# A change to a kernel

A Trainium2 kernel in Tile. Each change is traced through the code before it is run; then its result is given, and at the end why.

## The inputs

From the reference program:

~~~python
D_MODEL = 1024
BATCH = 1
SEQ = 1024
DEPTH = 1
D_MIX = D_MODEL
GDN_HEADS = 4
GDN_HEAD_DIM = 128
GDN_WIDTH = GDN_HEADS * GDN_HEAD_DIM
POOL_WINDOWS = (2, 4, 8, 16)
POOL_GROUPS = len(POOL_WINDOWS)
POOL_WIDTH = D_MIX - GDN_WIDTH
POOL_GROUP_DIM = POOL_WIDTH // POOL_GROUPS
CONV_K = 4
CHUNK = 64
D_FF = ((8 * D_MODEL // 3 + 255) // 256) * 256
D_IN = 4 * GDN_WIDTH + 2 * GDN_HEADS + POOL_WIDTH
N_MOD = 9
EPS = 1e-6
kernel_name = "hybrid_gdn_pool_macaron_adaln"
_drawn_inputs = setup_inputs
def setup_inputs(seed: int = 0) -> dict:
    key = jax.random.key(seed)
    ks = jax.random.split(key, 24)
    f32 = jnp.float32
    L, D = DEPTH, D_MODEL
    def nrm(k, shape, scale):
        return jax.random.normal(k, shape, f32) * scale
    def gain(k, shape):
        return 1.0 + 0.02 * jax.random.normal(k, shape, f32)
    dt = jnp.exp(jax.random.uniform(ks[11], (L, GDN_HEADS), f32, np.log(1e-3), np.log(1e-1)))
    return {
        "x": nrm(ks[0], (BATCH, SEQ, D), 1.0),
        "c": nrm(ks[1], (BATCH, D), 1.0),
        "w_ada": nrm(ks[2], (L, D, N_MOD * D), 0.5 * D ** -0.5),
        "b_ada": nrm(ks[3], (L, N_MOD * D), 0.01),
        "norm_ffn1": gain(ks[4], (L, D)),
        "ffn1_gate": nrm(ks[5], (L, D, D_FF), D ** -0.5),
        "ffn1_up": nrm(ks[6], (L, D, D_FF), D ** -0.5),
        "ffn1_down": nrm(ks[7], (L, D_FF, D), D_FF ** -0.5),
        "norm_mix": gain(ks[8], (L, D)),
        "w_in": nrm(ks[9], (L, D, D_IN), D ** -0.5),
        "conv_w": nrm(ks[10], (L, CONV_K, 3 * GDN_WIDTH), CONV_K ** -0.5),
        "a_log": jnp.log(jax.random.uniform(ks[12], (L, GDN_HEADS), f32, 1.0, 16.0)),
        "dt_bias": dt + jnp.log(-jnp.expm1(-dt)),
        "gdn_norm": gain(ks[13], (L, GDN_HEAD_DIM)),
        "pool_w": nrm(ks[14], (L, POOL_GROUPS, POOL_GROUP_DIM, POOL_GROUP_DIM), POOL_GROUP_DIM ** -0.5),
        "pool_scale": gain(ks[15], (L, POOL_WIDTH)),
        "w_out": nrm(ks[16], (L, D_MIX, D), D_MIX ** -0.5),
        "norm_ffn2": gain(ks[17], (L, D)),
        "ffn2_gate": nrm(ks[18], (L, D, D_FF), D ** -0.5),
        "ffn2_up": nrm(ks[19], (L, D, D_FF), D ** -0.5),
        "ffn2_down": nrm(ks[20], (L, D_FF, D), D_FF ** -0.5),
        "final_norm": gain(ks[21], (D,)),
    }
def setup_inputs(seed=0):
    import zlib
    import numpy as np
    out = dict(_drawn_inputs(seed))
    spreads = {}
    factors = {'b_ada': 5.518,
     'norm_ffn1': 8.0,
     'norm_mix': 8.0,
     'a_log': 2.745,
     'gdn_norm': 38.744,
     'pool_scale': 28.714,
     'norm_ffn2': 40.699,
     'final_norm': 7.84}
    for name, (base, spread) in spreads.items():
        noise = np.random.default_rng([zlib.crc32(name.encode()), seed]).standard_normal(out[name].shape)
        drawn = base * np.exp(spread * noise) if base else spread * noise
        out[name] = __import__('jax').numpy.asarray(drawn.astype(out[name].dtype))
    for name, factor in factors.items():
        out[name] = (out[name] * factor).astype(out[name].dtype)
    return out
~~~

## The kernel

This version passes the check below.

~~~python
from contextlib import ExitStack
import concourse.bass as bass
import concourse.tile as tile
from concourse import mybir
from concourse._compat import with_exitstack
from concourse.masks import make_identity
F32 = mybir.dt.float32
F32R = mybir.dt.float32r
AF = mybir.ActivationFunctionType
ALU = mybir.AluOpType
AX = mybir.AxisListType
P = 128
D = 1024
T = 1024
HT = 512
KT = D // P
DFF = 2816
NH = 4
NBH = 4
EPS = 1e-6
GROUPS = [(0, 4), (4, 4), (8, 4), (12, 4), (16, 3), (19, 3)]
WINDOWS = (2, 4, 8, 16)
@with_exitstack
def hybrid_layer_kernel(
    ctx: ExitStack,
    tc: tile.TileContext,
    x, c, w_ada, b_ada, norm_ffn1, ffn1_gate, ffn1_up, ffn1_down, norm_mix, w_in, conv_w,
    a_log, dt_bias, gdn_norm, pool_w, pool_scale, w_out, norm_ffn2, ffn2_gate, ffn2_up,
    ffn2_down, final_norm, out,
):
    nc = tc.nc
    V, S, G, PE = nc.vector, nc.scalar, nc.gpsimd, nc.tensor
    uid = [0]
    def nm(s):
        uid[0] += 1
        return f"{s}_{uid[0]}"
    const = ctx.enter_context(tc.tile_pool(name="const", bufs=1))
    apool = ctx.enter_context(tc.tile_pool(name="apool", bufs=1))
    hpool = ctx.enter_context(tc.tile_pool(name="hpool", bufs=1))
    gpool = ctx.enter_context(tc.tile_pool(name="gpool", bufs=1))
    rawp = ctx.enter_context(tc.tile_pool(name="rawp", bufs=4))
    splitp = ctx.enter_context(tc.tile_pool(name="splitp", bufs=6))
    work = ctx.enter_context(tc.tile_pool(name="work", bufs=2))
    small = ctx.enter_context(tc.tile_pool(name="small", bufs=4))
    psum = ctx.enter_context(tc.tile_pool(name="psum", bufs=2, space=bass.MemoryType.PSUM))
    dram = ctx.enter_context(tc.tile_pool(name="dram", bufs=1, space=bass.MemoryType.DRAM))
    def bank(tag="mm"):
        bufs = {"mm": 2, "aux": 3, "rec": 1, "po": 2}[tag]
        return psum.tile([P, HT], F32, tag=tag, bufs=bufs, name=nm(tag))
    def pm():
        return work.tile([P, HT], F32, tag="pm", bufs=4, name=nm("pm"))
    def cvt(n=HT):
        return work.tile([P, n], F32, tag="cv", bufs=4, padded_shape=[P, 528], name=nm("cv"))
    def gtile(i, dt=F32):
        return gpool.tile([P, HT], dt, tag=f"G{i}", name=nm(f"G{i}"))
    def atile(i):
        return apool.tile([P, HT], F32, tag=f"A{i}", name=nm(f"A{i}"))
    def htile(k, h):
        return hpool.tile([P, 2, HT], F32R, tag=f"H{k}_{h}", name=nm(f"H{k}_{h}"))
    def cst(shape, name):
        return const.tile(shape, F32, tag=name, name=name)
    ident = cst([P, P], "ident")
    make_identity(nc, ident)
    ones = cst([P, P], "ones")
    G.memset(ones, 1.0)
    mgt = cst([P, P], "mgt")
    G.affine_select(out=mgt, in_=ones, pattern=[[-1, P]], compare_op=ALU.is_gt, fill=0.0, base=0, channel_multiplier=1)
    mle = cst([P, P], "mle")
    G.affine_select(out=mle, in_=ones, pattern=[[1, P]], compare_op=ALU.is_ge, fill=0.0, base=0, channel_multiplier=-1)
    LEVELS = [16, 32, 64]
    lmask = cst([P, 3, P], "lmask")
    V.memset(lmask, 0.0)
    for i, s in enumerate(LEVELS):
        nb = P // (2 * s)
        v = lmask[:, i].rearrange("p (b two s) -> p b two s", two=2, s=s)[:, :, 0, :]
        o = ones.rearrange("p (b two s) -> p b two s", two=2, s=s)[:, :, 0, :]
        G.affine_select(out=v, in_=o, pattern=[[-2 * s, nb], [0, s]], compare_op=ALU.is_ge, fill=0.0, base=-s, channel_multiplier=1)
        G.affine_select(out=v, in_=v, pattern=[[2 * s, nb], [0, s]], compare_op=ALU.is_ge, fill=0.0, base=2 * s - 1, channel_multiplier=-1)
    ratio = cst([P, 4, 16], "ratio")
    V.memset(ratio, 1.0)
    for g, w in enumerate(WINDOWS):
        for t in range(w - 1):
            V.memset(ratio[:, g, t : t + 1], float(w) / (t + 1))
    epsc = cst([P, 1], "epsc")
    V.memset(epsc, EPS)
    neghalf = cst([P, 8], "neghalf")
    V.memset(neghalf, -0.5)
    crow = gtile(0)[0:8, 0:P]
    nc.sync.dma_start(out=crow, in_=c.rearrange("a (k p) -> (a k) p", p=P))
    xs = {}
    xv = x.rearrange("a (n p) d -> p (a n) d", p=P)
    A = {}
    def load_x(h):
        for n in range(4):
            if h == 0:
                t = hpool.tile([P, D], F32, tag=f"H{n}_1", name=nm("x"))
                nc.sync.dma_start(out=t, in_=xv[:, n])
                xs[h, n] = (t[:, 0:HT], t[:, HT:D])
            else:
                t = (gtile(8 + 2 * n), gtile(9 + 2 * n))
                for b in range(2):
                    nc.sync.dma_start(out=t[b], in_=xv[:, 4 + n, b * HT : (b + 1) * HT])
                xs[h, n] = t
    load_x(0)
    rows = gtile(2)[:, 0:P]
    rows2 = gtile(3)[0:48, 0:P]
    for lo, hi, v in ((0, 72, b_ada), (72, 80, norm_ffn1), (80, 88, norm_mix), (88, 96, norm_ffn2), (96, 100, pool_scale)):
        nc.gpsimd.dma_start(out=rows[lo:hi], in_=v.rearrange("a (k p) -> (a k) p", p=P))
    nc.gpsimd.dma_start(out=rows[100:101], in_=gdn_norm)
    nc.gpsimd.dma_start(out=rows2, in_=conv_w.rearrange("a j (k p) -> (a j k) p", p=P))
    cols = cst([P, 101], "cols")
    ccols = cst([P, 48], "ccols")
    cs = cst([P, 8], "cs")
    ps = bank("po")
    PE.transpose(ps[:, 0:8], crow, ident[0:8, 0:8])
    S.activation(cs, ps[:, 0:8], AF.Silu)
    ps = bank("po")
    PE.transpose(ps[:, 0:101], rows[0:101, :], ident[0:101, 0:101])
    PE.transpose(ps[:, 128:176], rows2, ident[0:48, 0:48])
    V.tensor_copy(cols, ps[:, 0:101])
    V.tensor_copy(ccols, ps[:, 128:176])
    def transpose_x(h):
        ss = small.tile([P, 2, 4], F32, tag="xss", bufs=2, name=nm("xss"))
        for n in range(4):
            for b in range(2):
                junk = cvt()
                if h == 0:
                    V.tensor_tensor_reduce(out=junk, in0=xs[h, n][b], in1=xs[h, n][b], scale=1.0, scalar=0.0, op0=ALU.mult, op1=ALU.add, accum_out=ss[:, b, n : n + 1])
                else:
                    S.activation(junk, xs[h, n][b], AF.Square, accum_out=ss[:, b, n : n + 1])
        rx = small.tile([P, 4], F32, tag="rx", bufs=2, name=nm("rx"))
        V.tensor_tensor(rx, ss[:, 0], ss[:, 1], op=ALU.add)
        S.activation(rx, rx, AF.Sqrt, bias=epsc, scale=1.0 / D)
        V.reciprocal(rx, rx)
        diag = cvt()
        for n in range(4):
            V.tensor_scalar(diag[:, n * P : (n + 1) * P], ident, rx[:, n : n + 1], None, op0=ALU.mult)
        for d in range(KT):
            ps = bank("aux")
            for n in range(4):
                PE.transpose(ps[:, n * P : (n + 1) * P], xs[h, n][d // 4][:, (d % 4) * P : (d % 4 + 1) * P], ident)
            A[d, h] = atile(d + 8 * h)
            S.copy(A[d, h], ps)
        ps = bank("aux")
        PE.matmul(ps, lhsT=ones, rhs=diag, start=True, stop=True)
        R = work.tile([P, HT], F32, tag="U", bufs=4, name=nm("R"))
        S.copy(R, ps)
        return R
    mod = [cst([P, 8], f"mod{j}") for j in range(9)]
    acol = [cst([P, 8], f"acol{i}") for i in range(3)]
    wav = w_ada.rearrange("a (k p) m -> p (a k) m", p=P)
    def ada_quarter(q):
        acc = work.tile([P, 2, 256], F32, tag="U", bufs=4, name=nm("ada"))
        tiles = []
        for i in range(4):
            t = hpool.tile([P, 2, 2, 256], F32, tag=f"H{4 + i}_0", name=nm("adah"))
            for k in range(2):
                nc.sync.dma_start(out=t[:, k], in_=w_ada.rearrange("a (k p) (j m) -> p (a k) j m", p=P, m=D)[:, 2 * i + k, 0:2, q * 256 : (q + 1) * 256])
            tiles.append(t)
        for k in range(KT):
            raw = tiles[k // 2][:, k % 2]
            if k == 0:
                V.tensor_scalar(acc, raw, cs[:, 0:1], None, op0=ALU.mult)
            else:
                V.scalar_tensor_tensor(acc, raw, cs[:, k : k + 1], acc, op0=ALU.mult, op1=ALU.add)
        ps = bank("aux")
        for j in range(2):
            for i in range(2):
                PE.transpose(ps[:, (2 * j + i) * P : (2 * j + i + 1) * P], acc[:, j, i * P : (i + 1) * P], ident)
        red = small.tile([P, 4], F32, tag="red", name=nm("red"))
        V.tensor_reduce(red, ps.rearrange("p (m k) -> p m k", k=P), axis=AX.X, op=ALU.add)
        for j in range(2):
            sl = slice(q * 2, q * 2 + 2)
            V.tensor_tensor(mod[j][:, sl], red[:, 2 * j : 2 * j + 2], cols[:, j * 8 + q * 2 : j * 8 + q * 2 + 2], op=ALU.add)
        V.scalar_tensor_tensor(acol[0][:, sl], mod[1][:, sl], 1.0, cols[:, 72 + q * 2 : 74 + q * 2], op0=ALU.add, op1=ALU.mult)
    def ada_chunk(j, ch):
        m0 = j * D + ch * 512
        acc = work.tile([P, HT], F32, tag="U", bufs=4, name=nm("ada"))
        for k in range(KT):
            raw = rawp.tile([P, HT], F32, tag="raw", name=nm("adaw"))
            nc.sync.dma_start(out=raw, in_=wav[:, k, m0 : m0 + 512])
            if k == 0:
                V.tensor_scalar(acc, raw, cs[:, 0:1], None, op0=ALU.mult)
            else:
                V.scalar_tensor_tensor(acc, raw, cs[:, k : k + 1], acc, op0=ALU.mult, op1=ALU.add)
        ps = bank("aux")
        for i in range(4):
            PE.transpose(ps[:, i * P : (i + 1) * P], acc[:, i * P : (i + 1) * P], ident)
        red = small.tile([P, 4], F32, tag="red", name=nm("red"))
        V.tensor_reduce(red, ps.rearrange("p (m k) -> p m k", k=P), axis=AX.X, op=ALU.add)
        V.tensor_tensor(mod[j][:, ch * 4 : ch * 4 + 4], red, cols[:, j * 8 + ch * 4 : j * 8 + ch * 4 + 4], op=ALU.add)
    fg = [cst([P, 8], f"fg{i}") for i in range(2)]
    def make_acol(i, ch):
        sl = slice(ch * 4, ch * 4 + 4)
        V.scalar_tensor_tensor(acol[i][:, sl], mod[3 * i + 1][:, sl], 1.0, cols[:, 72 + 8 * i + ch * 4 : 76 + 8 * i + ch * 4], op0=ALU.add, op1=ALU.mult)
    def wunit(src):
        n = src.shape[1]
        raw = rawp.tile([P, 4, P], F32, tag="raw", name=nm("raw"))
        nc.sync.dma_start(out=raw[:, :n], in_=src)
        ws = splitp.tile([P, 2, 4, P], F32R, tag="split", name=nm("split"))
        S.copy(ws[:, 0, :n], raw[:, :n])
        V.tensor_tensor(ws[:, 1, :n], raw[:, :n], ws[:, 0, :n].bitcast(F32), op=ALU.subtract)
        return ws
    def wcol(w, j, off=0):
        v = w.rearrange("a (k p) f -> p (a k) f", p=P)
        return [wunit(v[:, 4 * u : 4 * u + 4, off + j * P : off + (j + 1) * P]) for u in range(2)]
    def mm3(ps, ws, j, mv, first, last):
        PE.matmul(ps, lhsT=ws[:, 0, j], rhs=mv[0], start=first, stop=False)
        PE.matmul(ps, lhsT=ws[:, 0, j], rhs=mv[1], start=False, stop=False)
        PE.matmul(ps, lhsT=ws[:, 1, j], rhs=mv[0], start=False, stop=last)
    def hi_lo(dst, src):
        S.copy(dst[0], src)
        V.tensor_tensor(dst[1], src, dst[0].bitcast(F32), op=ALU.subtract)
    H = {}
    def norm_scale(acc):
        ps = bank("aux")
        PE.matmul(ps, lhsT=ones, rhs=acc, start=True, stop=True)
        R = work.tile([P, HT], F32, tag="U", bufs=4, name=nm("R"))
        S.activation(R, ps, AF.Sqrt, bias=epsc, scale=1.0 / D)
        V.reciprocal(R, R)
        return R
    def modulate(h, R, i, src, ks=range(KT)):
        for k in ks:
            xn = pm()
            a, b = acol[i][:, k : k + 1], mod[3 * i][:, k : k + 1]
            V.scalar_tensor_tensor(xn, src[k, h], a, R, op0=ALU.mult, op1=ALU.mult)
            ht = htile(k, h)
            H[k, h] = ht
            S.activation(ht[:, 0], xn, AF.Identity, bias=b)
            V.scalar_tensor_tensor(ht[:, 1], xn, b, ht[:, 0].bitcast(F32), op0=ALU.add, op1=ALU.subtract)
    def sq_add(acc, src, first):
        if first:
            S.activation(acc, src, AF.Square)
        else:
            sq = cvt()
            S.activation(sq, src, AF.Square)
            G.tensor_tensor(acc, acc, sq, op=ALU.add)
    def new_acc():
        return work.tile([P, HT], F32, tag="U", bufs=4, name=nm("acc"))
    def proj(ps, units, h):
        for k in range(KT):
            mm3(ps, units[k // 4], k % 4, (H[k, h][:, 0], H[k, h][:, 1]), k == 0, k == KT - 1)
    def ffn(wg, wu, wd, gate, hooks, after_half, kt_outer=False):
        wdv = wd.rearrange("a (f p) d -> p (a f) d", p=P)
        def silu(ps):
            s = cvt()
            S.activation(s, ps, AF.Silu)
            return s
        def glu(i, h, ps, s):
            g32 = pm()
            V.tensor_tensor(g32, ps, s, op=ALU.mult)
            gts[i, h] = (gtile(4 * i + 2 * h, F32R), gtile(4 * i + 2 * h + 1, F32R))
            hi_lo(gts[i, h], g32)
        for gi, (f0, nf) in enumerate(GROUPS):
            gts = {}
            i0 = 0
            if gi == 0 and kt_outer:
                for f in range(2):
                    for h in range(2):
                        glu(f, h, pss[f, 1, h], silu(pss[f, 0, h]))
                i0 = 2
            elif gi == 0:
                ug, uu, ug1 = wcol(wg, f0), wcol(wu, f0), wcol(wg, f0 + 1)
                s = {}
                for h in range(2):
                    for i, u in ((0, ug), (None, uu), (1, ug1)):
                        ps = bank()
                        proj(ps, u, h)
                        if i is None:
                            glu(0, h, ps, s[0, h])
                        else:
                            s[i, h] = silu(ps)
                uu1 = wcol(wu, f0 + 1)
                for h in range(2):
                    ps = bank()
                    proj(ps, uu1, h)
                    glu(1, h, ps, s[1, h])
                i0 = 2
            for i in range(i0, nf):
                for hk in hooks.get(f0 + i, ()):
                    hk()
                ug, uu = wcol(wg, f0 + i), wcol(wu, f0 + i)
                s = []
                for h in range(2):
                    ps = bank()
                    proj(ps, ug, h)
                    s.append(silu(ps))
                for h in range(2):
                    ps = bank()
                    proj(ps, uu, h)
                    glu(i, h, ps, s[h])
            last = gi == len(GROUPS) - 1
            def down(u, d, h):
                ps = bank()
                for i in range(nf):
                    mm3(ps, u, i, gts[i, h], i == 0, i == nf - 1)
                V.scalar_tensor_tensor(A[d, h], ps, gate[:, d : d + 1], A[d, h], op0=ALU.mult, op1=ALU.add)
            if not last:
                for d in range(KT):
                    u = wunit(wdv[:, f0 : f0 + nf, d * P : (d + 1) * P])
                    for h in range(2):
                        down(u, d, h)
            else:
                for h in range(2):
                    st = after_half[0](h)
                    for d in range(KT):
                        u = wunit(wdv[:, f0 : f0 + nf, d * P : (d + 1) * P])
                        down(u, d, h)
                        after_half[1](h, d, st)
                    after_half[2](h, st)
    def make_fg(i, j):
        V.tensor_scalar(fg[i], mod[j], 0.5, None, op0=ALU.mult)
    def w0_units(u):
        return [[wunit(w.rearrange("a (k p) f -> p (a k) f", p=P)[:, 4 * u : 4 * u + 4, f * P : (f + 1) * P]) for w in (ffn1_gate, ffn1_up)] for f in range(2)]
    def first_mm(h, ks):
        for k in ks:
            for f in range(2):
                for m in range(2):
                    mm3(pss[f, m, h], w0[f][m], k % 4, (H[k, h][:, 0], H[k, h][:, 1]), k == 0, k == KT - 1)
    pss = {(f, m, 0): bank("po" if f else "mm") for f in range(2) for m in range(2)}
    R0 = transpose_x(0)
    ada_quarter(0)
    w0 = w0_units(0)
    modulate(0, R0, 0, A, range(0, 2))
    first_mm(0, range(0, 2))
    ada_quarter(1)
    modulate(0, R0, 0, A, range(2, 4))
    load_x(1)
    first_mm(0, range(2, 4))
    R1 = transpose_x(1)
    modulate(1, R1, 0, A, range(0, 4))
    ada_quarter(2)
    ada_quarter(3)
    for f in range(2):
        for m in range(2):
            pss[f, m, 1] = bank("rec" if f + m == 2 else "aux")
    first_mm(1, range(0, 4))
    w0 = w0_units(1)
    modulate(0, R0, 0, A, range(4, 8))
    first_mm(0, range(4, 8))
    modulate(1, R1, 0, A, range(4, 8))
    first_mm(1, range(4, 8))
    hooks1 = {}
    seq = [(j, ch) for j in (2, 4, 3, 5, 7, 6, 8) for ch in range(2)]
    for i, (j, ch) in enumerate(seq):
        hooks1[2 + i] = [lambda j=j, ch=ch: ada_chunk(j, ch)]
    hooks1[3].append(lambda: make_fg(0, 2))
    hooks1[8] += [lambda: make_acol(1, 0), lambda: make_acol(1, 1)]
    hooks1[14] += [lambda: make_acol(2, 0), lambda: make_acol(2, 1)]
    hooks1[15].append(lambda: make_fg(1, 8))
    park = {}
    def mid1(h, d, acc):
        sq_add(acc, A[d, h], d == 0)
        park[d, h] = dram.tile([P, HT], F32, tag=f"park{d}_{h}", name=nm("park"))
        G.dma_start(out=park[d, h], in_=A[d, h])
    def end1(i):
        def f(h, acc):
            modulate(h, norm_scale(acc), i, A)
        return f
    ffn(
        ffn1_gate, ffn1_up, ffn1_down, fg[0],
        hooks1,
        (lambda h: new_acc(), mid1, end1(1)), kt_outer=True,
    )
    wba = cst([P, KT, 8], "wba")
    nc.sync.dma_start(out=wba, in_=w_in.rearrange("a (k p) f -> p (a k) f", p=P)[:, :, 2048:2056])
    wbs = const.tile([P, KT, 16], F32R, tag="wbs", name="wbs")
    S.copy(wbs[:, :, 0:8], wba)
    V.tensor_tensor(wbs[:, :, 8:16], wba, wbs[:, :, 0:8].bitcast(F32), op=ALU.subtract)
    dtb = cst([P, 4], "dtb")
    nc.sync.dma_start(out=dtb, in_=dt_bias.partition_broadcast(P).rearrange("p a h -> p (a h)"))
    alg = cst([P, 4], "alg")
    nc.sync.dma_start(out=alg, in_=a_log.partition_broadcast(P).rearrange("p a h -> p (a h)"))
    pw = cst([P, 4, P], "pw")
    nc.sync.dma_start(out=pw, in_=pool_w.rearrange("a g i o -> i (a g) o"))
    bas = {}
    def proj_ba(h):
        ps = bank()
        for k in range(KT):
            PE.matmul(ps[0:16], lhsT=wbs[:, k], rhs=H[k, h][:, 0], start=(k == 0), stop=False)
            PE.matmul(ps[0:16], lhsT=wbs[:, k], rhs=H[k, h][:, 1], start=False, stop=(k == KT - 1))
        bas[h] = gtile(14 + h)
        S.copy(bas[h][0:16], ps[0:16])
    beta = cst([P, NH, 8], "beta")
    gg = cst([P, NH, 8], "gg")
    ex = cst([P, 3, NH, 8], "ex")
    def gates():
        ps = bank("aux")
        for n in range(8):
            PE.transpose(ps[:, n * 16 : n * 16 + 16], bas[n // 4][0:16, (n % 4) * P : (n % 4 + 1) * P], ident[0:16, 0:16])
        gt = pm()
        off = [192]
        sb = gt[:, 0:128].rearrange("p (n j) -> p n j", j=16)
        V.tensor_copy(sb, ps[:, 0:128].rearrange("p (n j) -> p n j", j=16))
        bt = gt[:, 128:192].rearrange("p (n j) -> p n j", j=8)
        V.tensor_tensor(bt, sb[:, :, 0:8], sb[:, :, 8:16], op=ALU.add)
        bv = bt[:, :, 0:4].rearrange("p n h -> p h n")
        av = bt[:, :, 4:8].rearrange("p n h -> p h n")
        def t32():
            off[0] += 32
            return gt[:, off[0] - 32 : off[0]].rearrange("p (h n) -> p h n", n=8)
        e = t32()
        S.activation(beta, bv, AF.Sigmoid)
        xx = t32()
        V.tensor_tensor(xx, av, dtb.unsqueeze(2).broadcast_to([P, NH, 8]), op=ALU.add)
        ax = t32()
        V.scalar_tensor_tensor(ax, xx, -1.0, xx, op0=ALU.mult, op1=ALU.max)
        nea = gt[:, 400:404]
        S.activation(e, ax, AF.Exp, scale=-1.0)
        S.activation(nea, alg, AF.Exp)
        s1, s2, pl = t32(), t32(), t32()
        V.tensor_scalar(s2, e, 2.0, None, op0=ALU.add)
        V.reciprocal(s2, s2)
        V.tensor_tensor(s1, e, s2, op=ALU.mult)
        V.tensor_tensor(s2, s1, s1, op=ALU.mult)
        V.tensor_scalar(pl, s2, 2.0 / 17, None, op0=ALU.mult)
        for kk in (15, 13, 11, 9, 7, 5, 3):
            V.scalar_tensor_tensor(pl, pl, 2.0 / kk, s2, op0=ALU.add, op1=ALU.mult)
        V.scalar_tensor_tensor(pl, pl, 2.0, s1, op0=ALU.add, op1=ALU.mult)
        V.tensor_scalar(xx, xx, 0.0, None, op0=ALU.max)
        V.tensor_tensor(xx, xx, pl, op=ALU.add)
        V.tensor_scalar(nea, nea, -1.0, None, op0=ALU.mult)
        V.tensor_tensor(gg, xx, nea.unsqueeze(2).broadcast_to([P, NH, 8]), op=ALU.mult)
        ps = bank("aux")
        gv = gg.rearrange("p h n -> p (h n)")
        for i, m in enumerate((mle, mgt, ones)):
            PE.matmul(ps[:, i * 32 : i * 32 + 32], lhsT=m, rhs=gv, start=True, stop=True)
        S.activation(ex.rearrange("p i h n -> p (i h n)"), ps[:, 0:96], AF.Exp)
    qk = {}
    carry = cst([P, 12, 3], "carry")
    pcarry = cst([P, 4, 16], "pcarry")
    def conv_tile(ps, ct, h, dst):
        cv = cvt(528)
        if h == 0:
            V.memset(cv[:, 13:16], 0.0)
            S.copy(carry[:, ct], ps[:, 509:512])
        else:
            S.copy(cv[:, 13:16], carry[:, ct])
        S.copy(cv[:, 16:528], ps)
        acc = cvt()
        V.tensor_scalar(acc, cv[:, 16:528], ccols[:, 36 + ct : 37 + ct], None, op0=ALU.mult)
        for j in range(3):
            V.scalar_tensor_tensor(acc, cv[:, 13 + j : 525 + j], ccols[:, j * 12 + ct : j * 12 + ct + 1], acc, op0=ALU.mult, op1=ALU.add)
        S.activation(dst, acc, AF.Silu)
    def qkv_dst(hd, which, h):
        if which < 2:
            t = atile(4 * (hd % 3) + 2 * which + h)
        else:
            t = gtile(12 + h)
        qk[hd, which, h] = t
        return t
    def proj_qkv(hd, first=False):
        order = [0, 1, 2]
        if first:
            us = [wcol(w_in, 4 * w + hd) for w in order]
            for h in range(2):
                for w in order:
                    ps = bank()
                    proj(ps, us[w], h)
                    conv_tile(ps, 4 * w + hd, h, qkv_dst(hd, w, h))
                proj_ba(h)
        else:
            for w in order:
                u = wcol(w_in, 4 * w + hd)
                for h in range(2):
                    ps = bank()
                    proj(ps, u, h)
                    conv_tile(ps, 4 * w + hd, h, qkv_dst(hd, w, h))
    zs = {}
    def proj_z(hd):
        u = wcol(w_in, 12 + hd)
        for h in range(2):
            ps = bank()
            proj(ps, u, h)
            zs[hd, h] = work.tile([P, HT], F32, tag="zs", bufs=4, name=nm("zs"))
            S.activation(zs[hd, h], ps, AF.Silu)
    mix = {}
    b4 = [P, NBH, P]
    def v4(t):
        return t.rearrange("p (n j) -> p n j", n=NBH)
    def bc_cols(cl):
        return cl.unsqueeze(2).broadcast_to(b4)
    def bc_mask(m):
        return m.unsqueeze(1).broadcast_to(b4)
    def blk(t, n):
        return t[:, n * P : (n + 1) * P]
    def sm(shape, tag, bufs=3):
        return work.tile(shape, F32, tag=tag, bufs=bufs, name=nm(tag))
    def full(t):
        return t.rearrange("(n x) -> n x", x=16512)[:, 0:16384].rearrange("n (p c) -> p n c", c=P)
    def diag_blocks(t):
        return t.rearrange("(m y) -> m y", y=2064)[:, 0:2048].rearrange("m (r c) -> m r c", c=P)[:, :, 0:16]
    ones16 = ones[0:64, 0:16].unsqueeze(1).broadcast_to([64, 16, 16])
    XD = {}
    zt = cvt()
    V.memset(zt, 0.0)
    for par in range(2):
        for h in range(2):
            XD[par, h] = dram.tile([4 * 16512], F32, tag=f"xd{par}{h}", name=f"xd{par}{h}")
            G.dma_start(out=full(XD[par, h]), in_=v4(zt))
    def gdn_base(hd, sts):
        ub, xb, tb = (pm()[0:64, 0:256].rearrange("p (r c) -> p r c", c=16) for _ in range(3))
        for h in range(2):
            ud = dram.tile([4 * 16512], F32, tag=f"ud{h}", bufs=2, name=nm("ud"))
            nc.sync.dma_start(out=full(ud), in_=v4(sts[h]["U"]))
            dv = diag_blocks(ud)
            nc.sync.dma_start(out=ub[32 * h : 32 * h + 32], in_=dv)
        G.affine_select(out=xb, in_=ones16, pattern=[[1, 16], [-1, 16]], compare_op=ALU.is_equal, fill=0.0, base=0, channel_multiplier=0)
        for j in range(15, 0, -1):
            shp = [64, j, 16 - j]
            t = tb[:, 0:j, j:16]
            V.tensor_tensor(t, ub[:, 0:j, j : j + 1].broadcast_to(shp), xb[:, j : j + 1, j:16].broadcast_to(shp), op=ALU.mult)
            V.tensor_tensor(xb[:, 0:j, j:16], xb[:, 0:j, j:16], t, op=ALU.subtract)
        for h in range(2):
            dv = diag_blocks(XD[hd % 2, h])
            nc.sync.dma_start(out=dv, in_=xb[32 * h : 32 * h + 32])
            X = gset(hd, 2, h)
            nc.sync.dma_start(out=v4(X), in_=full(XD[hd % 2, h]))
            sts[h]["X"] = X
    def gdn_levels(hd, h, st):
        U, X = st["U"], st["X"]
        for i in range(4, 7):
            XT = pm()
            if i < 6:
                V.transpose(XT, X)
            else:
                ps = bank("aux")
                for n in range(4):
                    PE.transpose(blk(ps, n), blk(X, n), ident)
                S.copy(XT, ps)
            ps = bank("aux")
            for n in range(4):
                PE.matmul(blk(ps, n), lhsT=blk(U, n), rhs=blk(XT, n), start=True, stop=True)
            W = pm()
            V.tensor_tensor(v4(W), v4(ps), bc_mask(lmask[:, i - 4]), op=ALU.mult)
            psx = bank("aux")
            for n in range(4):
                PE.matmul(blk(psx, n), lhsT=blk(W, n), rhs=blk(X, n), start=True, stop=True)
            V.tensor_tensor(X, X, psx, op=ALU.subtract)
    def gdn_pre(hd, h):
        q, k, v = (qk[hd, w, h] for w in range(3))
        ns = slice(4 * h, 4 * h + 4)
        st = {}
        rhs = pm()
        G.tensor_tensor(v4(rhs), bc_mask(mle), bc_cols(gg[:, hd, ns]), op=ALU.mult)
        ps = bank("aux")
        PE.matmul(ps, lhsT=mgt, rhs=rhs, start=True, stop=True)
        dec = pm()
        S.activation(dec, ps, AF.Exp)
        G.affine_select(out=v4(dec), in_=v4(dec), pattern=[[0, NBH], [1, P]], compare_op=ALU.is_ge, fill=0.0, base=0, channel_multiplier=-1)
        ss = sm([P, 8], "ss", 4)
        junk = sm([P, P], "junk", 1)
        ktok = gset(hd, 0, h)
        ps = bank("aux")
        for n in range(4):
            PE.transpose(blk(ps, n), blk(k, n), ident)
        S.copy(ktok, ps)
        for n in range(4):
            S.activation(junk, blk(ktok, n), AF.Square, accum_out=ss[:, n : n + 1])
        ps = bank("aux")
        for n in range(4):
            PE.transpose(blk(ps, n), blk(q, n), ident)
        for n in range(4):
            S.activation(junk, blk(ps, n), AF.Square, accum_out=ss[:, 4 + n : 5 + n])
        V.tensor_scalar(ss, ss, EPS, None, op0=ALU.add)
        r = sm([P, 8], "r", 4)
        G.tensor_tensor(r, ss, neghalf, op=ALU.pow)
        sq = sm([P, 4], "sq", 4)
        V.tensor_tensor(sq, ss[:, 0:4], r[:, 0:4], op=ALU.mult)
        w = sm([P, 4], "w", 4)
        V.tensor_tensor(w, r[:, 0:4], r[:, 0:4], op=ALU.mult)
        V.tensor_tensor(w, w, beta[:, hd, ns], op=ALU.mult)
        nw = sm([P, 4], "nw", 4)
        V.tensor_scalar(nw, w, -1.0, None, op0=ALU.mult)
        nwe = sm([P, 4], "nwe", 4)
        V.tensor_tensor(nwe, nw, ex[:, 1, hd, ns], op=ALU.mult)
        rq2 = sm([P, 4], "rq2", 4)
        rq = sm([P, 4], "rq", 4)
        V.tensor_scalar(rq, r[:, 4:8], P ** -0.5, None, op0=ALU.mult)
        V.tensor_tensor(rq2, rq, rq, op=ALU.mult)
        vp = gset(hd, 1, h)
        ps = bank("aux")
        for n in range(4):
            PE.transpose(blk(ps, n), blk(v, n), ident)
        V.tensor_tensor(v4(vp), v4(ps), bc_cols(sq), op=ALU.mult)
        psk = bank("aux")
        for n in range(4):
            PE.matmul(blk(psk, n), lhsT=blk(k, n), rhs=blk(k, n), start=True, stop=True)
        dw = pm()
        V.tensor_tensor(v4(dw), v4(dec), bc_cols(w), op=ALU.mult)
        U = sm([P, HT], "U", 4)
        V.tensor_tensor(U, psk, dw, op=ALU.mult)
        psq = bank("aux")
        for n in range(4):
            PE.matmul(blk(psq, n), lhsT=blk(k, n), rhs=blk(q, n), start=True, stop=True)
        pt = gset(hd, 3, h)
        V.tensor_tensor(pt, psq, dec, op=ALU.mult)
        st.update(q=q, k=k, ktok=ktok, vp=vp, pt=pt, U=U, nw=nw, nwe=nwe, rq=rq, rq2=rq2)
        return st
    def gset(hd, i, h):
        j = 2 * i + h
        if hd % 2 == 0:
            return atile(12 + j) if j < 4 else gtile(j - 4)
        return gtile(4 + j)
    state = {}
    def gdn_rec(hd, h, st):
        if h == 0:
            s0 = sm([P, P], "S", 2)
            V.memset(s0, 0.0)
            state[hd] = s0
        po1, po2 = bank("po"), bank("po")
        ns = slice(4 * h, 4 * h + 4)
        for n in range(4):
            g = 4 * h + n
            s0 = state[hd]
            ps = bank("rec")
            PE.matmul(blk(ps, 0), lhsT=blk(st["k"], n), rhs=s0, start=True, stop=True)
            R = sm([P, P], "Rr", 2)
            V.scalar_tensor_tensor(R, blk(ps, 0), ex[:, 0, hd, g : g + 1], blk(st["vp"], n), op0=ALU.mult, op1=ALU.subtract)
            PE.matmul(blk(po1, n), lhsT=blk(st["q"], n), rhs=s0, start=True, stop=True)
            PE.matmul(blk(ps, 1), lhsT=blk(st["X"], n), rhs=R, start=True, stop=True)
            v3 = sm([P, P], "v3", 2)
            V.tensor_scalar(v3, blk(ps, 1), st["nwe"][:, n : n + 1], None, op0=ALU.mult)
            v2 = sm([P, P], "v2", 2)
            S.mul(v2, blk(ps, 1), st["nw"][:, n : n + 1])
            PE.matmul(blk(ps, 2), lhsT=blk(st["ktok"], n), rhs=v3, start=True, stop=True)
            s1 = sm([P, P], "S", 2)
            V.scalar_tensor_tensor(s1, s0, ex[:, 2, hd, g : g + 1], blk(ps, 2), op0=ALU.mult, op1=ALU.add)
            PE.matmul(blk(po2, n), lhsT=blk(st["pt"], n), rhs=v2, start=True, stop=True)
            state[hd] = s1
        o = st["vp"]
        V.tensor_tensor(v4(o), v4(po1), bc_cols(ex[:, 0, hd, ns]), op=ALU.mult)
        V.tensor_tensor(o, o, po2, op=ALU.add)
        oss = sm([P, 4], "oss", 2)
        junk = sm([P, P], "junk", 1)
        for n in range(4):
            S.activation(junk, blk(o, n), AF.Square, accum_out=oss[:, n : n + 1])
        sc = sm([P, 4], "sc", 2)
        V.scalar_tensor_tensor(sc, oss, 1.0 / P, st["rq2"], op0=ALU.mult, op1=ALU.mult)
        V.tensor_scalar(sc, sc, EPS, None, op0=ALU.add)
        G.tensor_tensor(sc, sc, neghalf[:, 0:4], op=ALU.pow)
        V.tensor_tensor(sc, sc, st["rq"], op=ALU.mult)
        V.tensor_tensor(v4(o), v4(o), bc_cols(sc), op=ALU.mult)
        ps = po1
        for n in range(4):
            PE.transpose(blk(ps, n), blk(o, n), ident)
        mix[hd, h] = gtile(14 + h) if hd == 0 else atile(2 + 2 * hd + h)
        V.scalar_tensor_tensor(mix[hd, h], ps, cols[:, 100:101], zs[hd, h], op0=ALU.mult, op1=ALU.mult)
    def gdn_head(hd):
        sts = [gdn_pre(hd, h) for h in range(2)]
        gdn_base(hd, sts)
        return sts
    def gdn_tail(hd, sts):
        for h in range(2):
            gdn_levels(hd, h, sts[h])
        proj_z(hd)
        for h in range(2):
            gdn_rec(hd, h, sts[h])
    def pool_groups():
        pend = []
        def finish():
            g, h, po = pend.pop()
            ps = bank()
            PE.matmul(ps, lhsT=pw[:, g], rhs=po, start=True, stop=True)
            mix[4 + g, h] = gtile(h) if g == 3 else atile(10 + 2 * g + h)
            S.mul(mix[4 + g, h], ps, cols[:, 96 + g : 97 + g])
        for g in range(4):
            w = WINDOWS[g]
            u = wcol(w_in, 16 + g, 8)
            for h in range(2):
                ps = bank()
                proj(ps, u, h)
                p = cvt(528)
                if h == 0:
                    V.memset(p[:, 0:16], 0.0)
                    S.copy(pcarry[:, g], ps[:, 496:512])
                else:
                    S.copy(p[:, 0:16], pcarry[:, g])
                S.copy(p[:, 16:528], ps)
                if pend:
                    finish()
                ab = [cvt(528), cvt(528)]
                cur, sh, lo = p, 1, 0
                for lev in range(g + 1):
                    nxt = ab[lev % 2]
                    lo += sh
                    G.tensor_tensor(nxt[:, lo:528], cur[:, lo:528], cur[:, lo - sh : 528 - sh], op=ALU.add)
                    cur = nxt
                    sh *= 2
                if h == 0:
                    V.tensor_tensor(cur[:, 16:32], cur[:, 16:32], ratio[:, g], op=ALU.mult)
                po = ab[(g + 1) % 2][:, 16:528]
                V.scalar_tensor_tensor(po, cur[:, 16:528], 1.0 / w, p[:, 16:528], op0=ALU.mult, op1=ALU.subtract)
                pend.append((g, h, po))
        finish()
    proj_qkv(0, first=True)
    gates()
    gs = {0: gdn_head(0)}
    proj_qkv(1)
    for hd in range(NH):
        if hd + 1 < NH:
            gs[hd + 1] = gdn_head(hd + 1)
        gdn_tail(hd, gs[hd])
        if hd + 2 < NH:
            proj_qkv(hd + 2)
    pool_groups()
    mixs = {}
    def mix_split(k, h):
        t = htile(k, h)
        hi_lo((t[:, 0], t[:, 1]), mix[k, h])
        mixs[k, h] = (t[:, 0], t[:, 1])
    for h in range(2):
        for k in (4, 5, 6, 7, 0, 1, 2):
            mix_split(k, h)
    acc = new_acc()
    tmp = {}
    wov = w_out.rearrange("a (k p) f -> p (a k) f", p=P)
    for d in range(KT):
        tmp[d] = gtile((2, 3, 12, 13, 0, 1, 14, 15)[d])
        G.dma_start(out=tmp[d], in_=park[d, 0])
    for d in range(KT):
        u = wcol(w_out, d)
        ps = bank()
        order = [4, 5, 6, 7, 0, 1, 2]
        for i, k in enumerate(order):
            mm3(ps, u[k // 4], k % 4, mixs[k, 0], i == 0, i == len(order) - 1)
        V.scalar_tensor_tensor(tmp[d], ps, mod[5][:, d : d + 1], tmp[d], op0=ALU.mult, op1=ALU.add)
    mix_split(3, 0)
    for d in range(KT):
        u = wunit(wov[:, 3:4, d * P : (d + 1) * P])
        ps = bank()
        mm3(ps, u, 0, mixs[3, 0], True, True)
        A[d, 0] = atile((4, 5, 6, 7, 12, 13, 14, 15)[d])
        V.scalar_tensor_tensor(A[d, 0], ps, mod[5][:, d : d + 1], tmp[d], op0=ALU.mult, op1=ALU.add)
        sq_add(acc, A[d, 0], d == 0)
    mix_split(3, 1)
    modulate(0, norm_scale(acc), 2, A)
    acc = new_acc()
    for d in range(KT):
        A[d, 1] = atile((0, 1, 2, 3, 10, 11, 8, 9)[d])
        G.dma_start(out=A[d, 1], in_=park[d, 1])
    for d in range(KT):
        u = wcol(w_out, d)
        ps = bank()
        for k in range(KT):
            mm3(ps, u[k // 4], k % 4, mixs[k, 1], k == 0, k == KT - 1)
        V.scalar_tensor_tensor(A[d, 1], ps, mod[5][:, d : d + 1], A[d, 1], op0=ALU.mult, op1=ALU.add)
        sq_add(acc, A[d, 1], d == 0)
    modulate(1, norm_scale(acc), 2, A)
    fn = []
    for b in range(2):
        fn.append(work.tile([P, HT], F32, tag="zs", bufs=4, name=nm("fn")))
        nc.sync.dma_start(out=fn[b], in_=final_norm[b * HT : (b + 1) * HT].partition_broadcast(P))
    outv = out.rearrange("a (n p) d -> p (a n) d", p=P)
    def final(h, st):
        for n in range(4):
            pss = [bank("po"), bank("po")]
            ssq = sm([P, 2], "fss", 2)
            junk = cvt()
            for b in range(2):
                for i in range(4):
                    PE.transpose(blk(pss[b], i), blk(A[4 * b + i, h], n), ident)
                S.activation(junk, pss[b], AF.Square, accum_out=ssq[:, b : b + 1])
            r = sm([P, 1], "fr", 2)
            V.tensor_tensor(r, ssq[:, 0:1], ssq[:, 1:2], op=ALU.add)
            S.activation(r, r, AF.Sqrt, bias=epsc, scale=1.0 / D)
            V.reciprocal(r, r)
            for b in range(2):
                o = pm()
                V.scalar_tensor_tensor(o, pss[b], r, fn[b], op0=ALU.mult, op1=ALU.mult)
                G.dma_start(out=outv[:, 4 * h + n, b * HT : (b + 1) * HT], in_=o)
    ffn(ffn2_gate, ffn2_up, ffn2_down, fg[1], {}, (lambda h: None, lambda h, d, st: None, final))
_INS = ['x', 'c', 'w_ada', 'b_ada', 'norm_ffn1', 'ffn1_gate', 'ffn1_up', 'ffn1_down', 'norm_mix', 'w_in', 'conv_w',
        'a_log', 'dt_bias', 'gdn_norm', 'pool_w', 'pool_scale', 'w_out', 'norm_ffn2', 'ffn2_gate', 'ffn2_up',
        'ffn2_down', 'final_norm']
def kernel(**inputs):
    import numpy as _np
    import concourse.bacc as _bacc
    from concourse.bass_utils import run_bass_kernel_spmd as _run
    nc = _bacc.Bacc("TRN2", target_bir_lowering=False, num_devices=1)
    arrays, args = {}, []
    for name in _INS:
        a = _np.ascontiguousarray(inputs[name])
        arrays[f"in_{name}"] = a
        args.append(nc.dram_tensor(f"in_{name}", a.shape, mybir.dt.from_np(a.dtype), kind="ExternalInput").ap())
    args.append(nc.dram_tensor("out_0", (1, T, D), F32, kind="ExternalOutput").ap())
    with tile.TileContext(nc) as tc:
        hybrid_layer_kernel(tc, *args)
    r = _run(nc, [arrays], core_ids=[0])
    return r.results[0]["out_0"]
~~~

## The check

Each version is built for the chip and then run in the instruction-level simulator with its race detector on. The run must end, and the outputs must be finite and agree with the reference within bounds. A version can fail by a data race, a semaphore race, a deadlock, NaN or inf, wrong values, a read of memory that it has not written, or a refusal by the build. The simulator fills memory that was never written with NaN and refuses most reads of bytes that still belong to an earlier tile. Tile gives a tile its slot at its first write; tiles of one tag take their slots in the order in which the code first writes them, while other ready work may be reordered; a deadlock over slots is found when the kernel is built. The race detector takes semaphore waits and drains, with what follows from them, as order. Queue order serves between TensorE's matmuls and transposes, except in the row-tile case below; on another engine it does not order a compute instruction's write after an earlier compute instruction's read, whatever the distance. It also counts as data races, when nothing orders them, two engines on one PSUM bank and 32-partition quadrant, reads included; two matmuls from different row tiles of one tiling mode into one bank and quadrant; and two Pool instructions in which different Q7 cores both read or both write the same 16 partitions, the cores being counted from each operand's start partition. A wait on an engine's compute instruction covers its earlier compute instructions. Most reads of SBUF or PSUM bytes last written under another tensor's name are refused, padding included.

## Change 1, to the kernel above

~~~diff
--- before.py
+++ after.py
@@ -29,7 +29,17 @@
     ffn2_down, final_norm, out,
 ):
     nc = tc.nc
-    V, S, G, PE = nc.vector, nc.scalar, nc.gpsimd, nc.tensor
+    pinned = set()
+    class Pin:
+        def __init__(self, engine, key):
+            self.engine, self.key = engine, key
+        def __getattr__(self, name):
+            f = getattr(self.engine, name)
+            def g(*args, **kwargs):
+                ins = f(*args, **kwargs)
+                return tc.keep_in_program_order(ins) if self.key in pinned else ins
+            return g
+    V, S, G, PE = Pin(nc.vector, "V"), Pin(nc.scalar, "S"), nc.gpsimd, Pin(nc.tensor, "PE")
     uid = [0]
     def nm(s):
         uid[0] += 1
@@ -317,6 +327,7 @@
             for f in range(2):
                 for m in range(2):
                     mm3(pss[f, m, h], w0[f][m], k % 4, (H[k, h][:, 0], H[k, h][:, 1]), k == 0, k == KT - 1)
+    pinned.add("V")
     pss = {(f, m, 0): bank("po" if f else "mm") for f in range(2) for m in range(2)}
     R0 = transpose_x(0)
     ada_quarter(0)
@@ -330,16 +341,18 @@
     R1 = transpose_x(1)
     modulate(1, R1, 0, A, range(0, 4))
     ada_quarter(2)
-    ada_quarter(3)
     for f in range(2):
         for m in range(2):
             pss[f, m, 1] = bank("rec" if f + m == 2 else "aux")
     first_mm(1, range(0, 4))
+    modulate(0, R0, 0, A, range(4, 6))
+    ada_quarter(3)
+    modulate(0, R0, 0, A, range(6, 8))
     w0 = w0_units(1)
-    modulate(0, R0, 0, A, range(4, 8))
     first_mm(0, range(4, 8))
     modulate(1, R1, 0, A, range(4, 8))
     first_mm(1, range(4, 8))
+    pinned.clear()
     hooks1 = {}
     seq = [(j, ch) for j in (2, 4, 3, 5, 7, 6, 8) for ch in range(2)]
     for i, (j, ch) in enumerate(seq):
~~~

### Trace

1. Diff, hunk by hunk.
   - Hunk 1: `V`, `S` and `PE` become `Pin` wrappers. A call is passed to the engine, and its instruction goes through `tc.keep_in_program_order` only while the key is in `pinned`. No buffer is touched.
   - Hunk 2: `pinned.add("V")` before `pss`. Only VectorE calls are pinned; "S" and "PE" are never added.
   - Hunk 3: `ada_quarter(3)` moves from before the creation and first write of `pss[f, m, 1]` to after `first_mm(1, range(0, 4))`. `modulate(0, R0, 0, A, range(4, 8))` is split into 4..5 and 6..7, with `ada_quarter(3)` between them. Tags touched: `H4_0`..`H7_0`, "aux", "U", "red", "pm". `pinned.clear()` follows.

2. The wrapper. `V.tensor_scalar(...)` reaches `__getattr__`, because `Pin` holds only `engine` and `key`; `g` passes all arguments on unchanged and returns the instruction. While `pinned` is empty, the call is the same as before. The body of `tc.keep_in_program_order` is not printed, so nothing is rested on it beyond its name: VectorE instructions stay in code order. No operand, shape or dtype changes, so no operand rule of the engines is newly involved.

3. Who supplies the columns in the moved code? `ada_quarter(q)` writes `mod[j][:, sl]` and `acol[0][:, sl]` with `sl = slice(q * 2, q * 2 + 2)`. Quarter 0 gives columns 0-1, quarter 2 gives 4-5 and quarter 3 gives 6-7. `modulate(0, R0, 0, A, range(4, 6))` reads columns 4 and 5, written by `ada_quarter(2)` earlier. `modulate(0, R0, 0, A, range(6, 8))` reads 6 and 7, written by `ada_quarter(3)` just before it. Every read has its writer earlier in the code, so no never-written column is read.

4. Tag "U", bufs=4. First writes in order: acc of quarter 0, acc of quarter 1, R1 and so on, with R0 written before quarter 0. R0 takes slot 1, q0 slot 2, q1 slot 3, R1 slot 4, q2 the slot q0 left, q3 the slot q1 left. R0 and R1 live on, while q0 and q1 end at their transposes. By count, q3 has a slot here.

5. Tag "split", bufs=6. `w0_units(0)` writes four tiles, last read by `first_mm(1, range(0, 4))`. `w0_units(1)` writes four more: two take free slots and two wait for that `first_mm`. It needs H of k 0..3 for h=1, which come from `modulate(1, R1, 0, A, range(0, 4))`, already supplied by quarters 0 and 1. This tag closes.

6. Tags `H4_0`..`H7_0`, in `hpool` with bufs=1, so one slot each. `ada_quarter` takes `hpool.tile([P, 2, 2, 256], F32, tag=f"H{4 + i}_0", ...)` for i=0..3, and `htile(k, h)` takes `tag=f"H{k}_{h}"`. For h=0 and k=4..7 these are the same four slots.
   - Before the change: quarters 0, 1, 2 and 3 fill and release the four slots in turn, and only then does `modulate(0, R0, 0, A, range(4, 8))` write `H4_0`..`H7_0` as htiles that stay.
   - After: quarter 2 releases; `modulate(0, R0, 0, A, range(4, 6))` writes `H[4, 0]` into `H4_0` and `H[5, 0]` into `H5_0`; then `ada_quarter(3)` has `nc.sync.dma_start(out=t[:, k], ...)` into a new tile of tag `H4_0` (i=0) and another of `H5_0` (i=1).
   Question: when do those slots come free? First writes of one tag go in code order, so the quarter-3 tile of `H4_0` comes after `H[4, 0]`.

7. Readers of `H[4, 0]`: `first_mm(0, range(4, 8))`, then `proj`, whose `for k in range(KT)` reads `H[k, h][:, 0]` and `[:, 1]` for each projection with h=0 in `ffn`, to the last f of the last group. The slot is released only after all of FFN 1's gate and up projections.

8. Does anything in FFN 1 need quarter 3? The first two tiles follow. `raw = tiles[k // 2][:, k % 2]` takes tile i=0 for k=0,1 and tile i=1 for k=2,3, so acc cannot even start before the `H4_0` DMA. acc feeds the transposes, `red`, then `mod[j][:, 6:8]` and `acol[0][:, 6:8]`. `modulate(0, R0, 0, A, range(6, 8))` reads these to make `H[6, 0]` and `H[7, 0]`, which `first_mm(0, range(4, 8))` and every `proj` with h=0 read. The circle is thus: quarter-3 DMA into `H4_0` waits for release of `H[4, 0]`; that release waits for all `proj` calls at h=0; they read `H[6, 0]`; `H[6, 0]` waits for columns 6-7; those wait for the quarter-3 DMA. No line breaks the circle.

9. Could other ready work be reordered to avoid it? If the quarter-3 tile took `H4_0` before `H[4, 0]`, the circle would vanish, but `H[4, 0]` is first written earlier in the code, and tiles of one tag keep that order. So the reordering is excluded for these two. The VectorE pin does not matter to it; the conflict is in the order of first writes.

10. Tag "aux", bufs=3, independently. In the `pss` loop, `bank("rec" if f + m == 2 else "aux")` gives "rec" only to (1, 1); (0, 0), (0, 1) and (1, 0) take "aux". All three are first written by `first_mm(1, range(0, 4))`, with `stop` only at k=7. They are read only in `ffn`, by `silu(pss[f, 0, h])` and `glu`, after `first_mm(1, range(4, 8))`. So all three aux slots are held.
    `ada_quarter(3)` then has `ps = bank("aux")`, written by `PE.transpose`, the fourth live aux tile. It needs one of the three released. Release needs `first_mm(1, range(4, 8))`, which needs `modulate(1, R1, 0, A, range(4, 8))`, which reads columns 6-7, written from this very `ps`. A second circle. Before the change, quarter 3's aux tile was first written ahead of the three accumulators, and `V.tensor_reduce(red, ps...)` freed it.

11. Remaining tags. "pm" and "red" have 4 buffers and short-lived tiles, so they add no hold. "mm", "po" and "rec" are unchanged by the move. No race question arises in the part that cannot be scheduled.

12. Weighing. Two independent slot circles were found, `H4_0`/`H5_0` (step 8) and "aux" (step 10), and each is certain on every order that keeps first writes of one tag in code order. Neither needs a particular timing. No value or race fault is met earlier, since the circle is found while slots are assigned at build time. The one unseen piece is `tc.keep_in_program_order`, on which neither circle depends. The forecast is that the version is expected to fail as a deadlock over tile slots.

Verdict before the run: it deadlocks (chance of passing: 2 in 100).

### Result

The version deadlocked.

~~~text
DeadlockException: Deadlock detected!
Tile adaw_177_844 (needed by I-845, InstDMACopy from kernel.py::191) is waiting for a slot of tag 'raw' of pool 'rawp' (bufs=4); all of that tag's slots are held by raw_144_675, raw_146_680, raw_148_685, raw_150_690.
Tile adah_134_635 (needed by I-636, InstDMACopy from kernel.py::168) is waiting for a slot of tag 'H4_0' of pool 'hpool' (bufs=1); all of that tag's slots are held by H4_0_130_626.
Tile adah_135_638 (needed by I-639, InstDMACopy from kernel.py::168) is waiting for a slot of tag 'H5_0' of pool 'hpool' (bufs=1); all of that tag's slots are held by H5_0_132_631.
If the tiles on a line above must be live at the same time, raise bufs= for their tag or give some of them another tag.
  line 800, in kernel: with tile.TileContext(nc) as tc:
~~~

## Trying a fix

Steps 6 to 8 found it: adah_134_635 and adah_135_638 wait for H4_0 and H5_0, held by H4_0_130_626 and H5_0_132_631. Step 10's "aux" circle also needs mending. The raw_144_675 to raw_150_690 line likely follows, its pinned subtractions queued behind quarter 3.

~~~diff
--- before.py
+++ after.py
@@ -164,5 +164,5 @@
         tiles = []
         for i in range(4):
-            t = hpool.tile([P, 2, 2, 256], F32, tag=f"H{4 + i}_0", name=nm("adah"))
+            t = hpool.tile([P, 2, 2, 256], F32, tag=f"H{4 + i}_1", name=nm("adah"))
             for k in range(2):
                 nc.sync.dma_start(out=t[:, k], in_=w_ada.rearrange("a (k p) (j m) -> p (a k) j m", p=P, m=D)[:, 2 * i + k, 0:2, q * 256 : (q + 1) * 256])
@@ -323,9 +323,8 @@
     def w0_units(u):
         return [[wunit(w.rearrange("a (k p) f -> p (a k) f", p=P)[:, 4 * u : 4 * u + 4, f * P : (f + 1) * P]) for w in (ffn1_gate, ffn1_up)] for f in range(2)]
-    def first_mm(h, ks):
+    def first_mm(h, ks, fms=((0, 0), (0, 1), (1, 0), (1, 1))):
         for k in ks:
-            for f in range(2):
-                for m in range(2):
-                    mm3(pss[f, m, h], w0[f][m], k % 4, (H[k, h][:, 0], H[k, h][:, 1]), k == 0, k == KT - 1)
+            for f, m in fms:
+                mm3(pss[f, m, h], w0[f][m], k % 4, (H[k, h][:, 0], H[k, h][:, 1]), k == 0, k == KT - 1)
     pinned.add("V")
     pss = {(f, m, 0): bank("po" if f else "mm") for f in range(2) for m in range(2)}
@@ -345,7 +344,8 @@
         for m in range(2):
             pss[f, m, 1] = bank("rec" if f + m == 2 else "aux")
-    first_mm(1, range(0, 4))
+    first_mm(1, range(0, 4), ((0, 0), (0, 1), (1, 1)))
     modulate(0, R0, 0, A, range(4, 6))
     ada_quarter(3)
+    first_mm(1, range(0, 4), ((1, 0),))
     modulate(0, R0, 0, A, range(6, 8))
     w0 = w0_units(1)
~~~

H4_1 to H7_1 are free until modulate(1, R1, 0, A, range(4, 8)), after quarter 3, and equally large. Two accumulators hold "aux" while quarter 3 takes the third slot; accumulator (1, 0) takes it after the reduction, still before w0 is replaced. Each group keeps its k order and its start at k = 0. The new risk is a circle through the VectorE pin: the "split" slot of `w0[1][0]` waits for the deferred matmuls, whose needed VectorE work stands earlier. No space is added. Chance of passing: 88 in 100.

The patched version passed the check.

The run confirms that the two edits together remove the deadlock; the patched version was not run on a chip. No run tested the H tag or the held-back accumulator alone, so neither the need for the second nor the "aux" circle is proven by a run. The patch cures the fault for the check. It gives up part of the early `first_mm`: (1, 0) follows quarter 3. Only quarter 3 needed the other tag.

## Why change 1 failed

The deciding rule comes from the check's text: tiles of one tag get their slots at first write, in code order. Tiles that are read until the end of a phase therefore must not fill all the slots of their tag when a later tile of that tag supplies that phase. The kernel before the change ran quarter 3 before any `htile(k, 0)` with k of 4 to 7, and before the three "aux" accumulators, were first written.

On a chip. The build stops while the instructions are being ordered, so no program exists and nothing reaches a chip.

The trace in hindsight. Steps 6 to 8 decided it, and the message names exactly the pair of tags found there. The list in step 11 leaves out tag 'raw', which the message prints first; this likely follows from the pin, which step 9 rightly kept out of the main circle.

The second circle, step 10, is not in the message: quarter 3 stops at its DMA, so its "aux" transposes never become ready. By the code it stands: three accumulators hold "aux" with bufs=3. The patched version lacks it: ahead of quarter 3 only (0, 0) and (0, 1) take "aux", and (1, 0) is first written after that quarter.

The forecast of a deadlock does not rest on the unprinted `tc.keep_in_program_order`.

To carry over. When a producer is moved below a consumer of an earlier part of its results, check each tag the producer uses, in SBUF and in PSUM, against its bufs: do tiles first written before the producer's tile, and last read only after its result, already hold all the slots?
